# Scheduling priority of the high/low weight splits for the v projection and the mLSTM output projection

A Trainium2 kernel in Tile, reviewed for correctness before it was run.

## The reference

~~~python
import jax
import jax.numpy as jnp
from jax import lax
import numpy as np
D_MODEL = 1024
BATCH = 1
SEQ = 256
DEPTH = 2
GRID_W = 64
CTX_LEN = 256
N_MIXERS = 3
CHUNK = 64
EPS = 1e-6
ALPHA = (2 * DEPTH) ** 0.25
BETA = (8 * DEPTH) ** -0.25
M_INNER = 2 * D_MODEL
M_HEADS = 4
M_DV = M_INNER // M_HEADS
M_DQK = M_DV // 2
M_CONV = 3
A_HEADS = 8
A_QLORA = 384
A_KVLORA = 256
A_DNOPE = 128
A_DROPE = 64
A_DV = 128
ROPE_BASE = 10000.0
Q_BLOCK = 128
G_HEADS = 4
G_DK = D_MODEL // (2 * G_HEADS)
G_DV = D_MODEL // G_HEADS
G_RANK = 16
G_TAU = 16.0
FFN_DIM = 2816
FFN_CONV = 3
kernel_name = "hybrid_mlstm_mla_gla_convffn_trunk"
def _count(kind):
    return len(range(kind, DEPTH, N_MIXERS))
def _layer_norm(x, g, b):
    xf = x.astype(jnp.float32)
    mu = jnp.mean(xf, -1, keepdims=True)
    var = jnp.mean(jnp.square(xf - mu), -1, keepdims=True)
    return ((xf - mu) * lax.rsqrt(var + EPS)).astype(x.dtype) * g + b
def _rms_norm(x, g):
    xf = x.astype(jnp.float32)
    return (xf * lax.rsqrt(jnp.mean(jnp.square(xf), -1, keepdims=True) + EPS)).astype(x.dtype) * g
def _head_rms_norm(x, g):
    B, T, H, d = x.shape
    return _rms_norm(x, g.reshape(H, d)).reshape(B, T, H * d)
def _dwconv(x, w, b):
    k = w.shape[0]
    y = lax.conv_general_dilated(x, w[:, None, :].astype(x.dtype), (1,), [(k // 2, k // 2)],
                                 dimension_numbers=("NWC", "WIO", "NWC"),
                                 feature_group_count=x.shape[-1])
    return y + b
def _modulation(cond, w, b):
    m = jax.nn.silu(cond) @ w + b
    return jnp.split(m[:, None, :], 6, axis=-1)
def _modulate(x, shift, scale):
    return x * (1 + scale) + shift
def _axial_angles(n_tokens):
    rows = n_tokens // GRID_W
    row = jnp.repeat(jnp.arange(rows, dtype=jnp.float32), GRID_W)
    col = jnp.tile(jnp.arange(GRID_W, dtype=jnp.float32), rows)
    n_freq = A_DROPE // 4
    inv_freq = ROPE_BASE ** (-jnp.arange(n_freq, dtype=jnp.float32) / n_freq)
    return row[:, None] * inv_freq, col[:, None] * inv_freq
def _rope_half(x, ang):
    x1, x2 = jnp.split(x, 2, axis=-1)
    cos = jnp.cos(ang).astype(x.dtype)
    sin = jnp.sin(ang).astype(x.dtype)
    return jnp.concatenate([x1 * cos - x2 * sin, x2 * cos + x1 * sin], -1)
def _axial_rope(x, ang_row, ang_col):
    xr, xc = jnp.split(x, 2, axis=-1)
    return jnp.concatenate([_rope_half(xr, ang_row), _rope_half(xc, ang_col)], -1)
def _time_flip(a, direction):
    return jnp.flip(a, axis=2) if direction == 1 else a
def _two_way(scan_fn, shared_c, gates_c, shared_l, gates_l, init):
    out_c, out_l = None, None
    for d in range(2):
        args_c = [_time_flip(a, d) for a in shared_c + tuple(g[d] for g in gates_c)]
        hc, state = scan_fn(*args_c, init)
        args_l = [_time_flip(a, d) for a in shared_l + tuple(g[d] for g in gates_l)]
        hl, _ = scan_fn(*args_l, state)
        hc, hl = _time_flip(hc, d), _time_flip(hl, d)
        out_c = hc if out_c is None else out_c + hc
        out_l = hl if out_l is None else out_l + hl
    return out_c, out_l
def _mlstm_chunk_scan(q, k, v, li, lf, state):
    B, H, T, _ = q.shape
    nc = T // CHUNK
    def chunks(a):
        a = a.astype(jnp.float32)
        return jnp.moveaxis(a.reshape(B, H, nc, CHUNK, *a.shape[3:]), 2, 0)
    tril = jnp.tril(jnp.ones((CHUNK, CHUNK), bool))
    def step(carry, inp):
        C, n, m = carry
        qc, kc, vc, ic, fc = inp
        b = jnp.cumsum(fc, axis=-1)
        dmat = jnp.where(tril, b[..., :, None] - b[..., None, :] + ic[..., None, :], -jnp.inf)
        inter = b + m[..., None]
        mj = jnp.maximum(inter, jnp.max(dmat, -1))
        wmat = jnp.exp(dmat - mj[..., None]) * jnp.einsum("bhjd,bhsd->bhjs", qc, kc)
        g = jnp.exp(inter - mj)
        num = g[..., None] * jnp.einsum("bhjd,bhde->bhje", qc, C) + jnp.einsum("bhjs,bhse->bhje", wmat, vc)
        den = g * jnp.einsum("bhjd,bhd->bhj", qc, n) + jnp.sum(wmat, -1)
        h = num / jnp.maximum(jnp.abs(den), jnp.exp(-mj))[..., None]
        bl = b[..., -1]
        ds = bl[..., None] - b + ic
        m_new = jnp.maximum(bl + m, jnp.max(ds, -1))
        kw = kc * jnp.exp(ds - m_new[..., None])[..., None]
        decay = jnp.exp(bl + m - m_new)
        C = decay[..., None, None] * C + jnp.einsum("bhsd,bhse->bhde", kw, vc)
        n = decay[..., None] * n + jnp.sum(kw, axis=2)
        return (C, n, m_new), h
    state, hs = lax.scan(step, state, tuple(chunks(a) for a in (q, k, v, li, lf)))
    return jnp.moveaxis(hs, 0, 2).reshape(B, H, T, -1), state
def _mlstm_inputs(h, w_up, conv_w, conv_b, w_qk, w_v, w_gates, b_gates):
    B, T, _ = h.shape
    x_m = h @ w_up
    x_c = jax.nn.silu(_dwconv(x_m, conv_w, conv_b))
    q, k = jnp.split(x_c @ w_qk, 2, axis=-1)
    q = q.reshape(B, T, M_HEADS, M_DQK).transpose(0, 2, 1, 3)
    k = k.reshape(B, T, M_HEADS, M_DQK).transpose(0, 2, 1, 3) * (M_DQK ** -0.5)
    v = (x_m @ w_v).reshape(B, T, M_HEADS, M_DV).transpose(0, 2, 1, 3)
    gates = jnp.einsum("bti,zig->zbgt", x_c, w_gates) + b_gates[:, None, :, None]
    li = gates[:, :, :M_HEADS].astype(jnp.float32)
    lf = jax.nn.log_sigmoid(gates[:, :, M_HEADS:].astype(jnp.float32))
    return (q, k, v), (li, lf)
def _mlstm_mixer(hl, hc, need_ctx, w_up, conv_w, conv_b, w_qk, w_v, w_gates, b_gates, w_og, norm_g, w_out):
    sh_l, gt_l = _mlstm_inputs(hl, w_up, conv_w, conv_b, w_qk, w_v, w_gates, b_gates)
    sh_c, gt_c = _mlstm_inputs(hc, w_up, conv_w, conv_b, w_qk, w_v, w_gates, b_gates)
    B = hl.shape[0]
    init = (jnp.zeros((B, M_HEADS, M_DQK, M_DV), jnp.float32),
            jnp.zeros((B, M_HEADS, M_DQK), jnp.float32),
            jnp.zeros((B, M_HEADS), jnp.float32))
    s_c, s_l = _two_way(_mlstm_chunk_scan, sh_c, gt_c, sh_l, gt_l, init)
    def out(h_in, s):
        Bq, T, _ = h_in.shape
        o = jax.nn.sigmoid(h_in @ w_og).reshape(Bq, T, M_HEADS, M_DV)
        hsum = o * s.transpose(0, 2, 1, 3).astype(h_in.dtype)
        return _head_rms_norm(hsum, norm_g) @ w_out
    return out(hl, s_l), (out(hc, s_c) if need_ctx else None)
def _mla_q(h, w_dq, q_norm, w_uq, ang):
    B, T, _ = h.shape
    q = (_rms_norm(h @ w_dq, q_norm) @ w_uq).reshape(B, T, A_HEADS, A_DNOPE + A_DROPE)
    if ang is None:
        return q
    q_nope, q_rope = jnp.split(q, [A_DNOPE], axis=-1)
    return jnp.concatenate([q_nope, _axial_rope(q_rope, ang[0][:, None], ang[1][:, None])], -1)
def _mla_kv(h, w_dkv, kv_norm, w_ukv, ang):
    B, T, _ = h.shape
    ckv, k_rope = jnp.split(h @ w_dkv, [A_KVLORA], axis=-1)
    if ang is not None:
        k_rope = _axial_rope(k_rope, ang[0], ang[1])
    kv = (_rms_norm(ckv, kv_norm) @ w_ukv).reshape(B, T, A_HEADS, A_DNOPE + A_DV)
    k_nope, v = jnp.split(kv, [A_DNOPE], axis=-1)
    k = jnp.concatenate([k_nope, jnp.broadcast_to(k_rope[:, :, None], (B, T, A_HEADS, A_DROPE))], -1)
    return k, v
def _attend(q, k, v):
    s = jnp.einsum("bqhd,bkhd->bhqk", q, k).astype(jnp.float32) * ((A_DNOPE + A_DROPE) ** -0.5)
    p = jax.nn.softmax(s, axis=-1).astype(v.dtype)
    return jnp.einsum("bhqk,bkhd->bqhd", p, v)
def _blocked_attend(q, k, v):
    B, T, H, d = q.shape
    qb = q.reshape(B, T // Q_BLOCK, Q_BLOCK, H, d).transpose(1, 0, 2, 3, 4)
    o = lax.map(lambda qi: _attend(qi, k, v), qb)
    return o.transpose(1, 0, 2, 3, 4).reshape(B, T, H, -1)
def _mla_mixer(hl, hc, need_ctx, ang, w_dq, q_norm, w_uq, w_dkv, kv_norm, w_ukv, w_out):
    B, T, _ = hl.shape
    kc, vc = _mla_kv(hc, w_dkv, kv_norm, w_ukv, None)
    kl, vl = _mla_kv(hl, w_dkv, kv_norm, w_ukv, ang)
    ql = _mla_q(hl, w_dq, q_norm, w_uq, ang)
    k_all = jnp.concatenate([kc, kl], axis=1)
    v_all = jnp.concatenate([vc, vl], axis=1)
    yl = _blocked_attend(ql, k_all, v_all).reshape(B, T, -1) @ w_out
    yc = None
    if need_ctx:
        qc = _mla_q(hc, w_dq, q_norm, w_uq, None)
        yc = _attend(qc, kc, vc).reshape(B, hc.shape[1], -1) @ w_out
    return yl, yc
def _gla_chunk_scan(q, k, v, la, S):
    B, H, T, _ = q.shape
    nc = T // CHUNK
    def chunks(a):
        a = a.astype(jnp.float32)
        return jnp.moveaxis(a.reshape(B, H, nc, CHUNK, *a.shape[3:]), 2, 0)
    tril = jnp.tril(jnp.ones((CHUNK, CHUNK), bool))
    def step(S, inp):
        qc, kc, vc, ac = inp
        b = jnp.cumsum(ac, axis=-2)
        inter = jnp.einsum("bhjd,bhde->bhje", qc * jnp.exp(b), S)
        rel = jnp.where(tril[:, :, None], b[:, :, :, None, :] - b[:, :, None, :, :], -jnp.inf)
        att = jnp.sum(qc[:, :, :, None, :] * kc[:, :, None, :, :] * jnp.exp(rel), axis=-1)
        o = inter + jnp.einsum("bhjs,bhse->bhje", att, vc)
        bl = b[:, :, -1:, :]
        S = jnp.exp(bl[:, :, 0, :, None]) * S + jnp.einsum("bhsd,bhse->bhde", kc * jnp.exp(bl - b), vc)
        return S, o
    S, os_ = lax.scan(step, S, tuple(chunks(a) for a in (q, k, v, la)))
    return jnp.moveaxis(os_, 0, 2).reshape(B, H, T, -1), S
def _gla_inputs(h, w_qk, w_v, w_a1, w_a2, b_a):
    B, T, _ = h.shape
    q, k = jnp.split(h @ w_qk, 2, axis=-1)
    q = q.reshape(B, T, G_HEADS, G_DK).transpose(0, 2, 1, 3) * (G_DK ** -0.5)
    k = k.reshape(B, T, G_HEADS, G_DK).transpose(0, 2, 1, 3)
    v = (h @ w_v).reshape(B, T, G_HEADS, G_DV).transpose(0, 2, 1, 3)
    z = jnp.einsum("zbtr,zrk->zbtk", jnp.einsum("btd,zdr->zbtr", h, w_a1), w_a2) + b_a[:, None, None, :]
    la = jax.nn.log_sigmoid(z.astype(jnp.float32)) / G_TAU
    la = la.reshape(2, B, T, G_HEADS, G_DK).transpose(0, 1, 3, 2, 4)
    return (q, k, v), (la,)
def _gla_mixer(hl, hc, need_ctx, w_qk, w_v, w_r, w_a1, w_a2, b_a, norm_g, w_out):
    sh_l, gt_l = _gla_inputs(hl, w_qk, w_v, w_a1, w_a2, b_a)
    sh_c, gt_c = _gla_inputs(hc, w_qk, w_v, w_a1, w_a2, b_a)
    init = jnp.zeros((hl.shape[0], G_HEADS, G_DK, G_DV), jnp.float32)
    s_c, s_l = _two_way(_gla_chunk_scan, sh_c, gt_c, sh_l, gt_l, init)
    def out(h_in, s):
        o = _head_rms_norm(s.transpose(0, 2, 1, 3).astype(h_in.dtype), norm_g)
        return (o * jax.nn.silu(h_in @ w_r)) @ w_out
    return out(hl, s_l), (out(hc, s_c) if need_ctx else None)
def _conv_ffn(h, w_in, conv_w, conv_b, w_out):
    gate, up = jnp.split(h @ w_in, 2, axis=-1)
    return (jax.nn.silu(_dwconv(gate, conv_w, conv_b)) * up) @ w_out
def setup_inputs(seed: int = 0) -> dict:
    key = jax.random.key(seed)
    keys = iter(jax.random.split(key, 48))
    D = D_MODEL
    nA, nB, nC = _count(0), _count(1), _count(2)
    def normal(shape):
        return jax.random.normal(next(keys), shape, jnp.float32)
    def dense(shape, fan_in, scale=1.0):
        return normal(shape) * (scale * fan_in ** -0.5)
    def gain(shape):
        return 1.0 + 0.05 * normal(shape)
    def bias(shape, s=0.02):
        return s * normal(shape)
    f_bias = jnp.asarray(np.linspace(3.0, 6.0, M_HEADS), jnp.float32)
    w_ukv = dense((nB, A_KVLORA, A_HEADS, A_DNOPE + A_DV), A_KVLORA)
    w_ukv = w_ukv.at[..., A_DNOPE:].multiply(BETA).reshape(nB, A_KVLORA, A_HEADS * (A_DNOPE + A_DV))
    return {
        "x": normal((BATCH, SEQ, D)),
        "c": normal((BATCH, D)),
        "ctx": normal((BATCH, CTX_LEN, D)),
        "c_ctx": normal((D,)),
        "ada_w": dense((DEPTH, D, 6 * D), D, 0.5),
        "ada_b": bias((DEPTH, 6 * D)),
        "ln_g": gain((DEPTH, 2, D)),
        "ln_b": bias((DEPTH, 2, D)),
        "ffn_w_in": dense((DEPTH, D, 2 * FFN_DIM), D, BETA),
        "ffn_conv_w": dense((DEPTH, FFN_CONV, FFN_DIM), FFN_CONV),
        "ffn_conv_b": bias((DEPTH, FFN_DIM)),
        "ffn_w_out": dense((DEPTH, FFN_DIM, D), FFN_DIM, BETA),
        "m_w_up": dense((nA, D, M_INNER), D),
        "m_conv_w": dense((nA, M_CONV, M_INNER), M_CONV),
        "m_conv_b": bias((nA, M_INNER)),
        "m_w_qk": dense((nA, M_INNER, 2 * M_HEADS * M_DQK), M_INNER),
        "m_w_v": dense((nA, M_INNER, M_HEADS * M_DV), M_INNER, BETA),
        "m_w_gates": dense((nA, 2, M_INNER, 2 * M_HEADS), M_INNER, 0.5),
        "m_b_gates": jnp.concatenate([0.1 * normal((nA, 2, M_HEADS)),
                                      f_bias + 0.1 * normal((nA, 2, M_HEADS))], axis=-1),
        "m_w_og": dense((nA, D, M_HEADS * M_DV), D),
        "m_norm_g": gain((nA, M_HEADS * M_DV)),
        "m_w_out": dense((nA, M_HEADS * M_DV, D), M_HEADS * M_DV, BETA),
        "a_w_dq": dense((nB, D, A_QLORA), D),
        "a_q_norm": gain((nB, A_QLORA)),
        "a_w_uq": dense((nB, A_QLORA, A_HEADS * (A_DNOPE + A_DROPE)), A_QLORA),
        "a_w_dkv": dense((nB, D, A_KVLORA + A_DROPE), D),
        "a_kv_norm": gain((nB, A_KVLORA)),
        "a_w_ukv": w_ukv,
        "a_w_out": dense((nB, A_HEADS * A_DV, D), A_HEADS * A_DV, BETA),
        "g_w_qk": dense((nC, D, 2 * G_HEADS * G_DK), D),
        "g_w_v": dense((nC, D, G_HEADS * G_DV), D, BETA),
        "g_w_r": dense((nC, D, G_HEADS * G_DV), D),
        "g_w_a1": dense((nC, 2, D, G_RANK), D),
        "g_w_a2": dense((nC, 2, G_RANK, G_HEADS * G_DK), G_RANK),
        "g_b_a": bias((nC, 2, G_HEADS * G_DK), 0.1),
        "g_norm_g": gain((nC, G_HEADS * G_DV)),
        "g_w_out": dense((nC, G_HEADS * G_DV, D), G_HEADS * G_DV, BETA),
    }
def reference(x, c, ctx, c_ctx, ada_w, ada_b, ln_g, ln_b,
              ffn_w_in, ffn_conv_w, ffn_conv_b, ffn_w_out,
              m_w_up, m_conv_w, m_conv_b, m_w_qk, m_w_v, m_w_gates, m_b_gates, m_w_og, m_norm_g, m_w_out,
              a_w_dq, a_q_norm, a_w_uq, a_w_dkv, a_kv_norm, a_w_ukv, a_w_out,
              g_w_qk, g_w_v, g_w_r, g_w_a1, g_w_a2, g_b_a, g_norm_g, g_w_out):
    ang = _axial_angles(x.shape[1])
    xc = ctx
    for i in range(DEPTH):
        need_ctx = i < DEPTH - 1
        kind, j = i % N_MIXERS, i // N_MIXERS
        ml = _modulation(c, ada_w[i], ada_b[i])
        mc = _modulation(c_ctx[None, :], ada_w[i], ada_b[i])
        hl = _modulate(x, ml[0], ml[1])
        hc = _modulate(xc, mc[0], mc[1])
        if kind == 0:
            yl, yc = _mlstm_mixer(hl, hc, need_ctx, m_w_up[j], m_conv_w[j], m_conv_b[j], m_w_qk[j], m_w_v[j],
                                  m_w_gates[j], m_b_gates[j], m_w_og[j], m_norm_g[j], m_w_out[j])
        elif kind == 1:
            yl, yc = _mla_mixer(hl, hc, need_ctx, ang, a_w_dq[j], a_q_norm[j], a_w_uq[j], a_w_dkv[j],
                                a_kv_norm[j], a_w_ukv[j], a_w_out[j])
        else:
            yl, yc = _gla_mixer(hl, hc, need_ctx, g_w_qk[j], g_w_v[j], g_w_r[j], g_w_a1[j], g_w_a2[j],
                                g_b_a[j], g_norm_g[j], g_w_out[j])
        x = _layer_norm(ALPHA * x + ml[2] * yl, ln_g[i, 0], ln_b[i, 0])
        f = _conv_ffn(_modulate(x, ml[3], ml[4]), ffn_w_in[i], ffn_conv_w[i], ffn_conv_b[i], ffn_w_out[i])
        x = _layer_norm(ALPHA * x + ml[5] * f, ln_g[i, 1], ln_b[i, 1])
        if need_ctx:
            xc = _layer_norm(ALPHA * xc + mc[2] * yc, ln_g[i, 0], ln_b[i, 0])
            fc = _conv_ffn(_modulate(xc, mc[3], mc[4]), ffn_w_in[i], ffn_conv_w[i], ffn_conv_b[i], ffn_w_out[i])
            xc = _layer_norm(ALPHA * xc + mc[5] * fc, ln_g[i, 1], ln_b[i, 1])
    return x
_drawn_inputs = setup_inputs
def setup_inputs(seed=0):
    import zlib
    import numpy as np
    out = dict(_drawn_inputs(seed))
    spreads = {}
    factors = {'ada_b': 4.315,
     'ffn_conv_b': 8.0,
     'm_conv_b': 7.301,
     'm_norm_g': 8.0,
     'a_w_dq': 8.0,
     'a_q_norm': 8.0,
     'a_w_uq': 8.0,
     'a_w_dkv': 4.931,
     'a_kv_norm': 8.0,
     'a_w_ukv': 3.536,
     'a_w_out': 4.612}
    for name, (base, spread) in spreads.items():
        noise = np.random.default_rng([zlib.crc32(name.encode()), seed]).standard_normal(out[name].shape)
        drawn = base * np.exp(spread * noise) if base else spread * noise
        out[name] = jnp.asarray(drawn.astype(out[name].dtype))
    for name, factor in factors.items():
        out[name] = (out[name] * factor).astype(out[name].dtype)
    return out
~~~

## The kernel before

This version passed the check below.

Parts that the change does not touch are left out, as marked.

~~~python
import numpy as np
from contextlib import ExitStack
import concourse.bass as bass
import concourse.tile as tile
from concourse import mybir
F32 = mybir.dt.float32
F32R = mybir.dt.float32r
I32 = mybir.dt.int32
AF = mybir.ActivationFunctionType
ALU = mybir.AluOpType
AX = mybir.AxisListType
D = 1024
SEQ = 256
CTX = 256
T = SEQ + CTX
DEPTH = 2
GRID_W = 64
EPS = 1e-6
ALPHA = float((2 * DEPTH) ** 0.25)
F = 2816
NF = F // 128
H0 = 4
H1 = 8
DN, DR, DV = 128, 64, 128
ROPE_BASE = 10000.0
NEG = -1e30
CW = 1024
NB, NRAW, NU, NS = 3, 3, 31, 15
SUMS = 5
AHEAD = 8
FIRST = {'mout': 30}
LNQ = 5
QA, QB, QC = 3, 4, 6
VE = {1: (3, 0), 2: (3, 0), 3: (3, 0)}
ADA_U, ADA_T, ADA_Q, ADA_M, ADA_F = 1.4, 1.3, 1.6, 0.6, 1.25
NUP = 6
NFD = 4
TAIL = {"mout": 4, "aout": 7, "fout1": 6}
WIDE = {"mout": 5, "aout": 7, "fout1": 10}
YTURN = 2
YLAST = ([("y21", j) for j in range(YTURN)] + [("yt4", j) for j in range(6)] +
         [("y21", j) for j in range(YTURN, 6)] + [("y22", j) for j in range(4)] +
         [("dkv", 0), ("y22", 4), ("dq", 0), ("ckT", 0), ("y22", 5)])
def _stat(w, m, kt0, nkt):
    k = w.shape[0] // 128
    a = w.reshape(k, 128, w.shape[1])[kt0:kt0 + nkt, :, m * 128:(m + 1) * 128]
    return a.transpose(1, 0, 2).reshape(128, nkt * 128)
def _mov(w, kt0, nkt):
    k = w.shape[0] // 128
    return w.reshape(k, 128, w.shape[1])[kt0:kt0 + nkt].transpose(1, 0, 2).reshape(128, -1)
def _plan():
    ids, order = {}, []
    def add(key, cols, wide=False):
        if key not in ids:
            ids[key] = (len(ids), cols)
        order.append((key, wide))
    for k in range(8):
        add(("upf", k, 0), NUP * 128)
    for m in range(NUP, 16):
        add(("up", m, 0), 1024)
    for s in range(4):
        for c in range(4):
            add(("og", s, c), 1024)
    for p in range(2):
        for j in range(4):
            for n in ("vt2", "v11", "vt3", "vt1"):
                add((n, p, j), 1024)
        for j in range(4):
            for n in ("v21", "vt4", "v22"):
                add((n, p, j), 1024)
    add(("gates", 0, 0), 256)
    for h in range(H0):
        for j in range(4):
            for c in range(2):
                add(("qk", (h * 2 + j) if j < 2 else (8 + h * 2 + j - 2), c), 1024)
    for g in range(2):
        for k in range(16):
            add(("mout", 0, k), 1024, g == 1 and k >= 16 - WIDE["mout"])
    for p in range(NF):
        add(("fin0", p, 0), 1024)
        add(("fin0", p, 1), 1024)
    cols = [1024] * 5 + [512]
    for j in range(6):
        for n in ("yt2", "y11", "yt3", "yt1"):
            add((n, 0, j), cols[j])
    for n, j in YLAST:
        if n == "dkv":
            for c, m in enumerate((3, 3, 2)):
                add(("dkv", 0, c), m * 320, True)
        elif n == "dq":
            for c in range(4):
                add(("dq", 0, c), 768, True)
        elif n != "ckT":
            add((n, 0, j), cols[j])
    for c in range(2):
        add(("ukn", 0, c), 1024, True)
    for c, n in enumerate((2, 1)):
        add(("uqr", 0, c), n * 512)
    for c in range(2):
        add(("uqn", 0, c), 1024)
    for c in range(2):
        add(("uv", 0, c), 1024, True)
    add(("uqn", 0, 2), 1024)
    for k in range(8):
        add(("aout", 0, k), 1024, k >= 8 - WIDE["aout"])
    for p in range(NF):
        add(("fin1", p, 0), 1024, p < 2)
        add(("fin1", p, 1), 1024, p < 2)
    for k in range(NF):
        add(("fout1", 0, k), 1024, k >= NF - WIDE["fout1"])
    return ids, order
def _pack(i):
    ids, _ = _plan()
    ws = np.zeros((len(ids), 128, CW), np.float32)
    gz = np.concatenate([i["m_w_gates"][0, 0], i["m_w_gates"][0, 1]], axis=1)
    ukv = i["a_w_ukv"][0].reshape(256, H1, DN + DV)
    uq = i["a_w_uq"][0].reshape(384, H1, DN + DR)
    ukn = np.ascontiguousarray(ukv[:, :, :DN]).reshape(256, H1 * DN)
    uv = np.ascontiguousarray(ukv[:, :, DN:]).reshape(256, H1 * DV)
    uqn = np.ascontiguousarray(uq[:, :, :DN]).reshape(384, H1 * DN)
    uqr = np.ascontiguousarray(uq[:, :, DN:]).reshape(384, H1 * DR)
    qn_blocks = np.concatenate([_stat(uqn, h, 0, 3) for h in range(H1)], axis=1)
    kn_blocks = np.concatenate([_stat(ukn, h, 0, 2) for h in range(H1)], axis=1)
    dkv_s = (0, 3, 6)
    for key, (n, cols) in ids.items():
        kind, a, c = key
        if kind == "upf":
            b = i["m_w_up"][0][a * 128:(a + 1) * 128, :cols]
        elif kind == "up":
            b = _stat(i["m_w_up"][0], a, 0, 8)
        elif kind == "og":
            b = _mov(i["m_w_og"][0][:, a * 512:(a + 1) * 512], 2 * c, 2)
        elif kind == "gates":
            b = gz.reshape(16, 128, 16).transpose(1, 0, 2).reshape(128, 256)
        elif kind[0] in "vy":
            x, y = {"11": (0, 0), "t1": (0, 1), "21": (1, 0), "t4": (1, 0)}.get(kind[1:], (1, 1))
            q = (i["m_w_v"] if kind[0] == "v" else i["ffn_w_out"])[0][:, (2 * a + y) * 512:(2 * a + y + 1) * 512]
            b = np.concatenate([q[k * 128:(k + 1) * 128] for k in (4 * c + x, 4 * c + 2 + x)[:cols // 512]], axis=1)
        elif kind == "qk":
            b = _stat(i["m_w_qk"][0], a, 8 * c, 8)
        elif kind == "mout":
            b = _mov(i["m_w_out"][0], c, 1)
        elif kind in ("fin0", "fin1"):
            b = _stat(i["ffn_w_in"][int(kind[-1])], a + NF * c, 0, 8)
        elif kind in ("fout0", "fout1"):
            b = _mov(i["ffn_w_out"][int(kind[-1])], c, 1)
        elif kind == "dkv":
            b = _mov(i["a_w_dkv"][0], dkv_s[c], cols // 320)
        elif kind == "dq":
            b = _mov(i["a_w_dq"][0], 2 * c, 2)
        elif kind == "ukn":
            b = kn_blocks[:, c * 1024:(c + 1) * 1024]
        elif kind == "uv":
            b = _mov(uv, c, 1)
        elif kind == "uqn":
            b = qn_blocks[:, c * 1024:(c + 1) * 1024]
        elif kind == "uqr":
            b = _mov(uqr, 2 * c, cols // 512)
        elif kind == "aout":
            b = _mov(i["a_w_out"][0], c, 1)
        ws[n, :, :cols] = b
    def col(a):
        a = np.asarray(a)
        k = a.shape[-1] // 128
        a = a.reshape(a.shape[:-1] + (k, 128))
        return np.moveaxis(a, -1, 0).reshape(128, -1)
    bg = np.zeros((128, 1), np.float32)
    for z in range(2):
        bg[32 * z:32 * z + 4, 0] = i["m_b_gates"][0, z, :4]
        bg[64 + 32 * z:64 + 32 * z + 4, 0] = i["m_b_gates"][0, z, 4:]
    parts = {
        "cond": np.stack([col(i["c"][0]), col(i["c_ctx"])], -1).reshape(128, 16),
        "ada_b": col(i["ada_b"][0, :2 * D]),
        "ln_g": col(i["ln_g"]), "ln_b": col(i["ln_b"]),
        "mcw": col(i["m_conv_w"][0]), "mcb": col(i["m_conv_b"][0]),
        "fcw0": col(i["ffn_conv_w"][0]), "fcb0": col(i["ffn_conv_b"][0]),
        "fcw1": col(i["ffn_conv_w"][1]), "fcb1": col(i["ffn_conv_b"][1]),
        "ada_c": col(i["ada_b"]),
        "mng": col(i["m_norm_g"][0]), "bg": bg,
        "qng": col(i["a_q_norm"][0]), "kvg": col(i["a_kv_norm"][0]),
    }
    off, o = {}, 0
    for k, v in parts.items():
        off[k] = (o, v.shape[1])
        o += v.shape[1]
    sm = np.concatenate(list(parts.values()), axis=1).astype(np.float32)
    rows = SEQ // GRID_W
    row = np.repeat(np.arange(rows, dtype=np.float32), GRID_W)
    cl = np.tile(np.arange(GRID_W, dtype=np.float32), rows)
    nf = DR // 4
    inv = np.float32(ROPE_BASE) ** (-np.arange(nf, dtype=np.float32) / np.float32(nf))
    ang = np.stack([row[:, None] * inv, cl[:, None] * inv], 1).astype(np.float32)
    cs, sn = np.cos(ang), np.sin(ang)
    cc = np.stack([cs, cs], 2).reshape(SEQ, DR)
    ss = np.stack([-sn, sn], 2).reshape(SEQ, DR)
    rope = np.stack([np.tile(cc, (1, H1)), np.tile(ss, (1, H1))], 0).astype(np.float32)
    tok = np.concatenate([i["ctx"][0], i["x"][0]], 0)
    tokT = np.ascontiguousarray(tok.T.reshape(8, 128, T))
    arrays = {
        "ws": ws, "sm": np.ascontiguousarray(sm), "rope": np.ascontiguousarray(rope),
        "tok": np.ascontiguousarray(tok), "tokT": tokT,
        "adaf": np.ascontiguousarray(i["ada_w"][0, :, :2 * D].reshape(2, 4, 128, 2, 8, 128).transpose(4, 0, 2, 1, 3, 5)
                                     [:NFD]).reshape(NFD, 2, 128, 1024),
        "adas": np.stack([_mov(i["ada_w"][0][:, f * 128:(f + 1) * 128], 0, 8) for f in range(8)]),
        "adaT": np.ascontiguousarray(i["ada_w"].transpose(0, 2, 1)).reshape(2, 6, 8, 128, D),
        "crow": np.stack([i["c"][0], i["c_ctx"]]),
        "ln_g": np.ascontiguousarray(i["ln_g"]).reshape(4, D),
        "ln_b": np.ascontiguousarray(i["ln_b"]).reshape(4, D),
    }
    return arrays, off
class Stream:
    def __init__(self, k, ids, order, ws):
        self.k, self.ids, self.order, self.ws = k, ids, order, ws
        self.n = len(order)
        self.nl = self.ns = self.nu = 0
        self.live, self.kept = [], []
        self.limit = self.n
        self.raw, self.hl, self.tags = {}, {}, {}
        self.nsum = 0
        keys = [x[0] for x in order]
        self.bufs = [(0, [("raw", NRAW)] * NRAW)]
        self.bufs.append((keys.index(("vt2", 0, 0)), [("acc", 2)] * 2 + [("ar", 2), ("ar", 2), ("ar1", 1)] + [("u", NU)] * 3 + self.bufs[0][1]))
        self.bufs.append((keys.index(("gates", 0, 0)), self.bufs[0][1]))
        self.bufs.append((keys.index(("yt2", 0, 0)), self.bufs[-1][1] + [("acc", 2)] * 2 + [("ar1", 1), ("junk", 1)] +
                          [("ar", 2)] * 2))
        self.bufs.append((keys.index(("y21", 0, YTURN)), self.bufs[-1][1][:7]))
        self.bufs.append((keys.index(("aout", 0, 0)), self.bufs[-1][1] + [("ar", 2)] * 2))
        self.y0 = keys.index(("yt2", 0, 0))
        self.slot, self.t2 = [], {}
        n = {}
        for j, key in enumerate(keys):
# ... lines 232 to 248 left out
    def _load(self):
# ... lines 250 to 255 left out
        else:
            t = k.pool.tile([128, CW], F32, tag="u" if tag == "t2" else tag, name="raw", bufs=bufs)
        if key[0] == "vt4":
            k.nc.sync.dma_start(t[:, :cols], k.t2d[key[1], key[2]][:, :cols])
            k.nc.gpsimd.dma_start(t[:, :cols], self.ws[n, :, :cols], accum_op=ALU.add)
        elif key[0] not in ("vt2", "yt2", "yt4"):
            k.nc.sync.dma_start(t[:, :cols], self.ws[n, :, :cols])
        self.raw[j] = t
        self.tags[j] = tag
        self.nl += 1
    def _sum(self, j):
        key = self.order[j][0]
        if key[0] in ("vt1", "yt1"):
            nc, pin = self.k.nc, self.k.tc.keep_in_program_order
            t2, b11, b22, b12 = [self.raw[i][:, :self.ids[key][1]] for i in range(j - 3, j + 1)]
# ... lines 271 to 273 left out
    def _split(self):
# ... lines 275 to 286 left out
        if wide:
            h, l = [k.pool.tile([128, CW], F32R, tag="u", name="wu", bufs=NU) for _ in range(2)]
        else:
            w = k.pool.tile([128, 2, CW], F32R, tag="w", name="w", bufs=NB)
            h, l = w[:, 0], w[:, 1]
            self.live.append(j)
        src = raw[:, :cols]
        if key[0] in FIRST:
            with k.tc.high_priority(FIRST[key[0]]):
                k.nc.scalar.copy(h[:, :cols], src)
                k.nc.vector.tensor_sub(l[:, :cols], src, h[:, :cols])
# ... lines 298 to 302 left out
        else:
            k.nc.scalar.copy(h[:, :cols], src)
            if key[0] == "vt2":
                k.nc.scalar.dma_start(k.t2d[key[1], key[2]][:, :cols], src)
            k.nc.vector.tensor_sub(l[:, :cols], src, h[:, :cols])
# ... lines 308 to 333 left out
class K:
    def __init__(self, tc, es, off, a):
        self.tc, self.nc, self.off, self.a = tc, tc.nc, off, a
        self.pool = es.enter_context(tc.tile_pool(name="sb", bufs=1))
        self.psp = es.enter_context(tc.tile_pool(name="ps", bufs=8, space=bass.MemoryType.PSUM))
        self.dr = es.enter_context(tc.tile_pool(name="dr", bufs=1, space=bass.MemoryType.DRAM))
        self.bg, self.bg2, self.acc2, self.late = [], [], 0, []
    def u(self, name="u", dt=F32R):
        return self.pool.tile([128, 2, 512], dt, tag="u", name=name, bufs=NU)
    def uf(self, name="uf"):
        return self.pool.tile([128, 1024], F32, tag="u", name=name, bufs=NU)
    def s2(self, name="s2"):
        return self.pool.tile([128, 512], F32, tag="s2", name=name, bufs=NS)
    def hf(self, name="hf"):
        return self.pool.tile([128, 2, 256], F32R, tag="s2", name=name, bufs=NS)
    def ps(self, name="ps"):
        return self.psp.tile([128, 512], F32, tag="ps", name=name)
    def tiny(self, n, name):
        return self.pool.tile([128, n], F32, tag="tiny%d" % n, name=name, bufs=6 if n < 8 else 4 if n < 16 else 2)
# ... lines 353 to 381 left out
    def setup(self):
        nc, p = self.nc, self.pool
        a = self.a
        self.sm = p.tile([128, a["sm"].shape[1]], F32, name="sm")
# ... lines 386 to 388 left out
        jp = p.tile([128, 128], I32, tag="s2", name="jp", bufs=NS)
        nc.gpsimd.iota(jp, pattern=[[1, 128]], base=0, channel_multiplier=-1)
        self.ident = p.tile([128, 128], F32, name="ident")
        nc.vector.tensor_scalar(self.ident, jp, 0.0, None, op0=ALU.is_equal)
        self.mask = p.tile([128, 2, 128], F32, name="mask")
        nc.vector.tensor_scalar(self.mask[:, 0], jp, 0.0, NEG, op0=ALU.is_gt, op1=ALU.mult)
        nc.vector.tensor_scalar(self.mask[:, 1], jp, 0.0, NEG, op0=ALU.is_lt, op1=ALU.mult)
        self.k1 = p.tile([128, 1], F32, name="k1")
        nc.vector.memset(self.k1, 1.0)
        self.zero = p.tile([128, 512], F32R, tag="s2", name="zero", bufs=NS)
        nc.vector.memset(self.zero.bitcast(F32), 0.0)
        self.keps = p.tile([128, 1], F32, name="keps")
        nc.vector.memset(self.keps, EPS)
        self.cond = p.tile([128, 8, 2], F32, name="cond")
        nc.scalar.activation(self.cond.rearrange("p a b -> p (a b)"), self.smc("cond"), AF.Silu)
        self.condr = p.tile([128, 8, 4], F32R, name="condr")
        self.split(self.condr[:, :, 0:2], self.condr[:, :, 2:4], self.cond)
        self.mod0 = p.tile([128, 2, 8, 2], F32, name="mod0")
        self.modc = {(0, c): self.mod0[:, c] for c in range(2)}
        self.gd = {}
        self.adav = p.tile([128, 32], F32, name="adav")
        nc.vector.memset(self.adav, 0.0)
        for l in range(2):
            for c in (3, 4) if l == 0 else (0, 1, 3, 4):
                self.modc[l, c] = p.tile([128, 8, 2], F32, name="mod%d%d" % (l, c))
            for c in (2, 5):
                self.gd[l, c] = self.dr.tile([2, D], F32, name="gd%d%d" % (l, c))
    def ada_hi(self, f, h):
        hi, lo = [self.pool.tile([128, 1024], F32R, tag="u", name="adas", bufs=NU) for _ in range(2)]
# ... lines 418 to 456 left out
    def ada_sum(self, f, j):
        nc = self.nc
        w = self.adat[f]
        o = self.pool.tile([128, 1024], F32, tag="junk", name="junk", bufs=1)
# ... lines 461 to 466 left out
    def ada_bg(self, l, c, k0, k1, nconds):
# ... lines 468 to 473 left out
        for k in range(k0, k1):
            w = self.art.pop(0)
            self.ar_load()
            for j in range(nconds):
                o = self.pool.tile([128, 1024], F32, tag="junk", name="junk", bufs=1)
# ... lines 479 to 485 left out
        if c in (2, 5):
            t = self.pool.tile([128, 32], F32, tag="adat", name="adat", bufs=1)
# ... lines 488 to 493 left out
    def ar_load(self):
        if self.arq:
            l, c, k = self.arq.pop(0)
            w = self.pool.tile([128, 1024], F32, tag=("ar", "ar", "ar1")[self.nar % 3], name="ar", bufs=(2, 2, 1)[self.nar % 3])
# ... lines 498 to 500 left out
    def bc_load(self, gate=True):
        self.bc = []
        for j in range(2):
            r = self.pool.tile([128, 1024], F32, tag="acc", name="bc", bufs=2)
# ... lines 505 to 543 left out
    def start_up(self):
        nc, st = self.nc, self.st
        self.hT = []
        self.xcd = self.dr.tile([16, 128, 512], F32, name="xcd")
        self.xmd = self.dr.tile([16, 128, 512], F32, name="xmd")
        self.t2d = {(p, j): self.dr.tile([128, 1024], F32, name="t2d") for p in range(2) for j in range(4)}
# ... lines 550 to 552 left out
        def load(f):
# ... lines 554 to 564 left out
            for op in ("w", "x") if f == 0 else ("x", "w"):
# ... lines 566 to 571 left out
                r = self.pool.tile([128, 1024], F32, tag=tag, name="raw0", bufs=bufs)
# ... lines 573 to 576 left out
        def w_hi(f):
            t = self.pool.tile([128, 2, CW], F32R, tag="w", name="w", bufs=NB)
# ... lines 579 to 606 left out
        with self.tc.manual_schedule(engines={e.PE, e.DVE, e.Activation, e.Pool, e.SP}):
            for f in range(5):
                load(f)
            self.bc = [self.pool.tile([128, 1024], F32, tag="acc", name="bc", bufs=2) for _ in range(2)]
# ... lines 611 to 746 left out
    def w_og(self):
        self.od = self.dr.tile([H0, 4, 128, 512], F32, name="od")
# ... lines 749 to 787 left out
    def w_v(self):
        nc, st, A = self.nc, self.st, self.xA
        self.vd = self.dr.tile([H0, 4, 128, 512], F32, name="vd")
# ... lines 791 to 799 left out
        for p in range(2):
            p6, p1, p7, p5 = [pair("tok") for _ in range(4)]
            for i in range(4):
                for name, ps, x in (("vt2", p6, "S2"), ("v11", p1, 1), ("vt3", p7, "S3"), ("vt1", p5, "S1")):
                    w = st.use((name, p, i))
                    for h in range(2):
                        prod(ps, A[x, 2 * i + h], w, h, 2 * i + h)
                    self.tick(1)
                    if p == 1 and (name == "vt1" or i and name == "v11"):
                        self.xc_load(len(self.xc) + len(self.xcr))
            u1, u3, u4 = [], [], []
# ... lines 811 to 827 left out
            for i in range(4):
                for name, ps, x in (("v21", p2, 2), ("vt4", p4, 3), ("v22", p3, "S4")):
                    w = st.use((name, p, i))
                    for h in range(2):
# ... lines 832 to 853 left out
    def gate_chain(self, gp):
# ... lines 855 to 857 left out
        R = slice(0, 64)
        sel = self.pool.tile([32, 128], F32R, tag="s2", name="sel", bufs=NS)
# ... lines 860 to 896 left out
        self.ad = self.dr.tile([2, 4, 512], F32, name="ad")
# ... lines 898 to 907 left out
        self.gcol = self.pool.tile([128, 2, 4, 64], F32, tag="s2", name="gcol", bufs=NS)
# ... lines 909 to 927 left out
    def s_mm(self, h):
# ... lines 929 to 944 left out
        S = []
# ... lines 946 to 950 left out
    def head(self, h, S, big=False):
# ... lines 952 to 962 left out
        P = []
        for g in range(3):
            jbs = [0, 1] if g == 0 else [g + 1]
            if big:
                w = self.uf("W")
                W = [w[:, 0:512], w[:, 512:1024]]
            else:
                W = [self.s2("W0"), self.s2("W1")]
# ... lines 971 to 1000 left out
            R = self.tiny(4, "R")
# ... lines 1002 to 1155 left out
    def ln_mod_cols(self, ln, l, c, cond):
        nc = self.nc
        A = self.tiny(8, "lnA")
        B = self.tiny(8, "lnB")
# ... lines 1160 to 1298 left out
    def act_sums(self, j, x1, x2):
# ... lines 1300 to 1303 left out
        if j % 2 == 0:
            self.fd.append(self.dr.tile([128, 3, 512], F32, name="fd"))
# ... lines 1306 to 1572 left out
    def rope_load(self):
        self.ropet = []
        for t in range(2):
            r = self.pool.tile([128, 2, 512], F32, tag="ar", name="rope", bufs=2)
            self.nc.sync.dma_start(r, self.a["rope"][:, t * 128:(t + 1) * 128, :].rearrange("a p f -> p a f"))
            self.ropet.append((r[:, 0], r[:, 1]))
    def mla(self, hc, context, ctx_T, residual):
# ... lines 1580 to 1631 left out
        def rotary(i):
# ... lines 1633 to 1637 left out
            u = self.pool.tile([128, 512], F32R, tag="s2", name="qrT", bufs=NS)
# ... lines 1639 to 1641 left out
        def scores(h):
            Ps = []
            for t in range(2):
# ... lines 1645 to 1653 left out
                P = self.s2("P1")
# ... lines 1655 to 1660 left out
        def trans(h, Ps):
            PT = []
# ... lines 1663 to 1696 left out
        for t in range(2):
            r = self.s2("qr")
            self.rope_rows(r, pss[t], t, 512)
            u = self.pool.tile([128, H1, 2, 64], F32R, tag="u", name="qrs", bufs=NU)
# ... lines 1701 to 1733 left out
def build(tc, off, a, out):
    es = ExitStack()
    with es:
# ... lines 1737 to 1753 left out
        S = None
        tt = None
        k.hn = {}
        for h in range(H0):
# ... lines 1758 to 1769 left out
            S = k.s_mm(h)
# ... lines 1771 to 1775 left out
        for i in range(8):
            k.outmm("mout", range(i, i + 1), hn, pc, 0, 16, 2)
            next(vs, None)
        k.drain()
        tt = k.av(3)
        k.bg = [k.post(3, tt)]
        k.outmm("mout", range(8, 12), hn, pc, 0, 16, 1)
        k.drain()
        tokr = a["tok"].rearrange("(t p) d -> t p d", p=128)
        xr = k.res_load(tokr, 0)
        gate = k.bcast(k.gd[0, 2][1:2, :], "gate")
        k.outmm("mout", range(12, 16), hn, pc, 0, 16, 1, n2=ADA_M)
        x1d = k.dr.tile([4, 128, D], F32, name="x1d")
        gb = {}
        h0 = [k.u("h0") for _ in range(8)]
        def after0(pss, xr, gate, g, ln, l, c, dst, xdst):
            cond = 1 - g
            A, B = k.ln_mod_cols(ln, l, c, cond)
# ... lines 1794 to 1802 left out
        gate = k.bcast(k.gd[0, 2][0:1, :], "gate")
        k.outmm("mout", range(6), hn, pl, 256, 16, 1, n2=ADA_M)
        k.outmm("mout", range(6, 16 - TAIL["mout"]), hn, pl, 256, 16, 1)
        k.drain()
        k.outmm("mout", range(16 - TAIL["mout"], 16), hn, pl, 256, 16, 1, True)
        k.hn = {}
        h0f = lambda i: (h0[i][:, 0], h0[i][:, 1])
# ... lines 1810 to 1822 left out
        x2d = k.dr.tile([2, 128, D], F32, name="x2d")
# ... lines 1824 to 1854 left out
        x3d = k.dr.tile([2, 128, D], F32, name="x3d")
# ... lines 1856 to 1876 left out
def kernel(**inputs):
# ... lines 1878 to 1883 left out
    for n, v in arrays.items():
        feeds["in_" + n] = v
        aps[n] = nc.dram_tensor("in_" + n, v.shape, mybir.dt.from_np(v.dtype), kind="ExternalInput").ap()
    out = nc.dram_tensor("out_0_dram", (SEQ, D), F32, kind="ExternalOutput").ap()
# ... lines 1888 to 1892 left out
~~~

## The change

The `FIRST` table names the weight kinds whose split into a rounded high part and a low remainder is scheduled ahead of other ready work. The change raises the boost for `mout` from 30 to 50. It also adds all seven block kinds of the seven-product v projection, so their ScalarE copy and VectorE subtraction run early and TensorE does not wait for weights. The arithmetic, the stream order and the buffer counts are meant to stay as they were.

~~~diff
--- before.py
+++ after.py
@@ -27,9 +27,9 @@
 CW = 1024
 NB, NRAW, NU, NS = 3, 3, 31, 15
 SUMS = 5
 AHEAD = 8
-FIRST = {'mout': 30}
+FIRST = {'mout': 50, 'v11': 50, 'vt1': 50, 'vt3': 50, 'vt2': 50, 'v21': 50, 'v22': 50, 'vt4': 50}
 LNQ = 5
 QA, QB, QC = 3, 4, 6
 VE = {1: (3, 0), 2: (3, 0), 3: (3, 0)}
 ADA_U, ADA_T, ADA_Q, ADA_M, ADA_F = 1.4, 1.3, 1.6, 0.6, 1.25
~~~

## The check

The check is the build for the chip, then a run in the instruction-level simulator with its race detector on. The run must end, and the outputs must be finite and agree with the reference within bounds. The ways it can end:

A. it passes
B. a data race: two accesses to the same memory (SBUF, PSUM or DRAM) that nothing orders, a PSUM bank conflict among them
C. a semaphore race: a wait that different increments can meet, or an increment or clear that is not ordered with a wait and can change what the wait sees
D. deadlock or hang: instructions wait on each other for ever, whether the build finds the cycle, the simulator stops, or the run times out
E. NaN or inf turns up in an output or on the way
F. wrong values: finite, but they differ from the reference by more than the check allows
G. a read of memory that was never written or still holds another tile's data, or an access out of bounds
H. the build refuses the kernel: no space, an operand or instruction that the hardware rules do not allow, or a check of the builder such as low-precision accumulation
I. the chip stops the program with an error

## The review, before the run

The edit is one dictionary, but `FIRST` does more than set a number. In `_split` it selects a branch: `if key[0] in FIRST:` runs a body of its own, and the old behaviour of the v kinds sits in the final `else:`. The two bodies must therefore be compared statement by statement for each new key.

**v11, vt1, vt3, v21, v22, vt4.** The `else` body does `k.nc.scalar.copy(h[:, :cols], src)` and `k.nc.vector.tensor_sub(l[:, :cols], src, h[:, :cols])`. The `FIRST` body does the same two under `high_priority`. These six keys lose nothing.

**vt2.** The `else` body has a third statement: `if key[0] == "vt2": k.nc.scalar.dma_start(k.t2d[key[1], key[2]][:, :cols], src)`. The `FIRST` body as shown has no such store. With `'vt2': 50` in the table, control never reaches the `else`, so the store is not traced for any of the eight vt2 blocks (p = 0..1, j = 0..3).

**Who else writes t2d.** `start_up` creates `self.t2d = {(p, j): self.dr.tile([128, 1024], ...)}`, eight DRAM tiles with no initial contents. The only writer in view is the skipped store. `_load` does not fetch vt2 from `ws`, because `elif key[0] not in ("vt2", "yt2", "yt4")` excludes it. Its raw tile is handled through `_sum`, whose shown code takes the four raw tiles of the group. Lines 271-273 and 298-302 are not visible. A second store there would make the one in the `else` redundant.

**Who reads t2d.** `_load`, for each of the eight vt4 blocks, runs `k.nc.sync.dma_start(t[:, :cols], k.t2d[key[1], key[2]][:, :cols])`, then adds `ws` with `accum_op=ALU.add`. All eight loads now read a DRAM tile that nothing wrote. A tile gets its slot at its first write, so these tiles have no write to obtain one from. If the read gets as far as the simulator, the bytes are unwritten memory filled with NaN. The accumulating DMA keeps the NaN. vt4 is then split and multiplied into `p4`, and from there it would reach v and the output. The read comes before any NaN result.

**Ordering of the old path.** Previously the store wrote t2d and the vt4 load read it, so Tile ordered the pair as a read after a write. With the writer gone there is no edge to wait on. No second conflicting access exists either, so this is not a race.

**Slots.** `w` has NB = 3, and `h, l = w[:, 0], w[:, 1]` is unchanged. No tile allocation is added. First writes within a tag keep code order, so a higher priority does not permute `w` or `raw` slots. Removing vt2's store only shortens the life of its raw tile. A slot deadlock from the larger boost is possible but has little to support it.

**The mout boost, 30 to 50.** This branch was already used for `mout`, which has no side store. Only the ready order changes, and Tile still generates the semaphores.

**PSUM and semaphores.** The bank count, matmul order and accumulation flags are not touched. All waits are generated by Tile.

**yt2 and yt4.** These are not in `FIRST` and keep their old path. No t2d access is shown for the y kinds.

**Numerics.** The split formula is identical in both branches. Finite wrong values would need t2d to hold stale finite data.

The least trusted place is the `if key[0] in FIRST` branch of `_split` for vt2, together with the vt4 load. The remaining doubt is whether the unwritten read is reported as such or first shows up as NaN.

A 4%, B 2%, C 1%, D 4%, E 19%, F 3%, G 60%, H 6%, I 1%.

Forecast: G

## The result

The version produced NaN or inf.

~~~text
NonfiniteError: t2d_99 has 131072 nan elements, 100%
~~~

## The repair

A later version passed the same check. Against the failing version:

~~~diff
--- before.py
+++ after.py
@@ -22,19 +22,19 @@
 H0 = 4
 H1 = 8
 DN, DR, DV = 128, 64, 128
 ROPE_BASE = 10000.0
 NEG = -1e30
 CW = 1024
 NB, NRAW, NU, NS = 3, 3, 31, 15
 SUMS = 5
 AHEAD = 8
-FIRST = {'mout': 50, 'v11': 50, 'vt1': 50, 'vt3': 50, 'vt2': 50, 'v21': 50, 'v22': 50, 'vt4': 50}
+FIRST = {'mout': 50, 'v21': 50, 'v22': 50}
 LNQ = 5
 QA, QB, QC = 3, 4, 6
 VE = {1: (3, 0), 2: (3, 0), 3: (3, 0)}
 ADA_U, ADA_T, ADA_Q, ADA_M, ADA_F = 1.4, 1.3, 1.6, 0.6, 1.25
 NUP = 6
 NFD = 4
 TAIL = {"mout": 4, "aout": 7, "fout1": 6}
 WIDE = {"mout": 5, "aout": 7, "fout1": 10}
 YTURN = 2
~~~

## Why

The change added `vt2` to `FIRST`, and `FIRST` decides more than a priority. In `_split`, `if key[0] in FIRST:` opens a branch of its own. Its shown body copies `src` to `h` and subtracts to get `l`, both under `high_priority`.

The last `else` does the same two steps, but for `vt2` it does a third: `if key[0] == "vt2":` followed by `k.nc.scalar.dma_start(k.t2d[key[1], key[2]][:, :cols], src)`. Once `vt2` is a key of `FIRST`, the `else` is never entered for it, so that store is not issued for any of the eight blocks (p = 0..1, j = 0..3).

`start_up` only allocates the tiles: `self.t2d = {(p, j): self.dr.tile([128, 1024], F32, name="t2d") ...}`. In the code shown, the skipped store is their only writer. `_load` still reads them for every `vt4` block, with `k.nc.sync.dma_start(t[:, :cols], k.t2d[key[1], key[2]][:, :cols])`, and then adds the `ws` block on top with `accum_op=ALU.add`.

The simulator fills unwritten memory with NaN. A t2d tile holds 128 × 1024 = 131072 elements, and the message reports exactly that: `t2d_99 has 131072 nan elements, 100%`. A full `vt2` block is 1024 columns wide, so the store would have covered the whole tile. A tile that is all NaN fits one that was never written. It does not fit a partial store or a rounding fault. The message names the DRAM tile itself, not a product or an output.

The repair takes `vt2` out of `FIRST`. Its split falls back to the `else`, the store is issued again, and Tile again has a write of t2d for the `vt4` load to wait on. This cures the fault: the data that `vt4` needs is produced again, and no check is loosened.

The repair also removes `v11`, `vt1`, `vt3` and `vt4`. For these the shown `FIRST` body and the shown `else` body do the same work, so removing them should not matter to this fault. `mout` stays at 50, and `v21` and `v22` stay in the table. Since the repaired version passes, neither the larger boost nor the early split of those two kinds is the cause.

The smallest repair the code supports is to drop only the `'vt2': 50` entry, or to repeat the store inside the `FIRST` branch. Both are not run.

The evidence leaves some things open. No run removes `vt2` alone, so whether the other four kinds would pass at priority 50 is not shown. Lines 298 to 302 are left out and might treat some of those kinds in another way. The message names no instruction; the `vt4` load is the only reader of t2d shown.

## On a chip

Yes, it would do harm. By the code, the `vt4` load would read whatever the DRAM held at those addresses and add the weights to it, so the v projection would be wrong, and nothing in the code shown would report it. This rests on the code; what such DRAM holds on a chip is not shown.

## The review in hindsight

The review named the cause but chose another letter. It compared the two branches of `_split` statement by statement, and found that `vt2` loses its store while all eight `vt4` loads still read t2d. That is the fault.

The step that went wrong is the one drawn from "The read comes before any NaN result." From it the review judged it more likely that an unwritten read would be reported as a read fault, though it named this as its remaining doubt and gave NaN 19%. It leaned on "these tiles have no write to obtain one from", as if a DRAM tile with no writer would be stopped earlier; the run printed a nonfinite error on t2d instead.

The review had already written the deciding sentence: "the bytes are unwritten memory filled with NaN". Nothing in the code as printed shows t2d taking over bytes that still belong to an earlier tile. In this run, with only NaN fill in the F32 DRAM tile t2d, the read showed up as NaN in its source. The review also expected NaN to surface downstream in `p4` and the output, while the message names the t2d tile itself.

## What to carry to other kernels

When a table that looks like a tuning knob also selects a branch, compare the branches statement by statement for each key added. Look for side effects, such as a store, that only the old branch performs. For every scratch DRAM tile, list its writers again after such a change; in this run a tile that lost the only writer shown appeared as 100% NaN under its own name, with the element count equal to the tile's size.
